# A change to a kernel

A Trainium2 kernel in raw Bass. Each change is traced through the code before it is run; then its result is given, and at the end why.

## The inputs

From the reference program:

~~~python
D_MODEL = 2048
BATCH = 1
SEQ = 512
DEPTH = 1
MIX_WIDTH = D_MODEL
ATTN_WIDTH = D_MODEL // 2
CONV_WIDTH = MIX_WIDTH - ATTN_WIDTH
DIFF_HEAD_DIM = 64
N_DIFF_HEADS = ATTN_WIDTH // (2 * DIFF_HEAD_DIM)
DIFF_V_DIM = 2 * DIFF_HEAD_DIM
Q_BLOCK = 128
CONV_K = 3
IN_COLS = 3 * ATTN_WIDTH + 3 * CONV_WIDTH
PEER_HEADS = 8
PEER_N_KEYS = 128
PEER_N_EXPERTS = PEER_N_KEYS * PEER_N_KEYS
PEER_QUERY_DIM = 256
PEER_HALF = PEER_QUERY_DIM // 2
PEER_TOPK = 16
TOKEN_BLOCK = 128
EPS = 1e-6
kernel_name = "hymba_diffattn_shortconv_peer"
_drawn_inputs = setup_inputs
def setup_inputs(seed: int = 0) -> dict:
    key = jax.random.key(seed)
    ks = jax.random.split(key, 17)
    def nrm(k, shape, scale):
        return jax.random.normal(k, shape, jnp.float32) * scale
    return {
        "x": nrm(ks[0], (BATCH, SEQ, D_MODEL), 1.0),
        "attn_norm_g": 1.0 + nrm(ks[1], (DEPTH, D_MODEL), 0.02),
        "w_in": nrm(ks[2], (DEPTH, D_MODEL, IN_COLS), D_MODEL ** -0.5),
        "q_norm_g": 1.0 + nrm(ks[3], (DEPTH, DIFF_HEAD_DIM), 0.02),
        "k_norm_g": 1.0 + nrm(ks[4], (DEPTH, DIFF_HEAD_DIM), 0.02),
        "lambda_q1": nrm(ks[5], (DEPTH, DIFF_HEAD_DIM), 0.1),
        "lambda_k1": nrm(ks[6], (DEPTH, DIFF_HEAD_DIM), 0.1),
        "lambda_q2": nrm(ks[7], (DEPTH, DIFF_HEAD_DIM), 0.1),
        "lambda_k2": nrm(ks[8], (DEPTH, DIFF_HEAD_DIM), 0.1),
        "subln_g": 1.0 + nrm(ks[9], (DEPTH, DIFF_V_DIM), 0.02),
        "conv_w": nrm(ks[10], (DEPTH, CONV_K, CONV_WIDTH), CONV_K ** -0.5),
        "w_out": nrm(ks[11], (DEPTH, MIX_WIDTH, D_MODEL), MIX_WIDTH ** -0.5),
        "ffn_norm_g": 1.0 + nrm(ks[12], (DEPTH, D_MODEL), 0.02),
        "peer_w_q": nrm(ks[13], (DEPTH, D_MODEL, PEER_HEADS * PEER_QUERY_DIM), D_MODEL ** -0.5),
        "peer_subkeys": nrm(ks[14], (DEPTH, PEER_HEADS, 2, PEER_N_KEYS, PEER_HALF), PEER_HALF ** -0.5),
        "peer_u": nrm(ks[15], (DEPTH, PEER_N_EXPERTS, D_MODEL), D_MODEL ** -0.5),
        "peer_v": nrm(ks[16], (DEPTH, PEER_N_EXPERTS, D_MODEL), 0.5),
    }
def setup_inputs(seed=0):
    import zlib
    import numpy as np
    out = dict(_drawn_inputs(seed))
    spreads = {}
    factors = {'k_norm_g': 3.005, 'lambda_q1': 156.227, 'subln_g': 2.811, 'ffn_norm_g': 2.93}
    for name, (base, spread) in spreads.items():
        noise = np.random.default_rng([zlib.crc32(name.encode()), seed]).standard_normal(out[name].shape)
        drawn = base * np.exp(spread * noise) if base else spread * noise
        out[name] = __import__('jax').numpy.asarray(drawn.astype(out[name].dtype))
    for name, factor in factors.items():
        out[name] = (out[name] * factor).astype(out[name].dtype)
    return out
~~~

## The kernel

This version passes the check below. Parts that the changes do not touch are left out, as marked.

~~~python
from contextlib import ExitStack
import math
import concourse.bass as bass
from concourse import mybir
F32 = mybir.dt.float32
F32R = mybir.dt.float32r
U32 = mybir.dt.uint32
ALU = mybir.AluOpType
ACT = mybir.ActivationFunctionType
AX = mybir.AxisListType
P = 128
SEQ = 512
D = 2048
KT = D // P
TB = SEQ // P
# ... lines 16 to 23 left out
PEER_HEADS = 8
N_KEYS = 128
N_EXPERTS = N_KEYS * N_KEYS
HALF = 128
TOPK = 16
# ... lines 29 to 38 left out
RING = 8
# ... lines 40 to 46 left out
LATE_AHEAD = RING // 2
# ... lines 48 to 108 left out
def dots_of(tile):
    return one_or_two_behind(tile, DOTS_CAUGHT_UP)
# ... lines 111 to 129 left out
def decoder_layer(nc, x, attn_norm_g, w_in, q_norm_g, k_norm_g, lambda_q1, lambda_k1, lambda_q2, lambda_k2,
                  subln_g, conv_w, w_out, ffn_norm_g, peer_w_q, peer_subkeys, peer_u, peer_v, out):
    ctx = ExitStack()
    with ctx:
        def sb(name, shape, dt=F32):
            return ctx.enter_context(nc.sbuf_tensor(name, shape, dt))
# ... lines 136 to 197 left out
        v_ring = [at(f"v_ring{i}", 8 * i if i < 4 else 112 + 8 * i, [P, D]) for i in range(RING)]
# ... lines 199 to 216 left out
            return nc.alloc_sbuf_tensor_at(name, shape, dt, offset=taken[0] - size)
        seg_rows = [nc.alloc_sbuf_tensor_at("near_rows", [P, D], F32, offset=late), far_rows]
        seg_turned = [nc.alloc_sbuf_tensor_at("near_turned", [P, QUADS, KT, QUAD], F32, offset=late + 8 * KB), far_turned]
        half_rows = [nc.alloc_sbuf_tensor_at(f"half_rows{i}", [P, D // HALVES], F32, offset=late + 4 * KB * i) for i in range(2)]
        half_rows.append(at("half_rows2", 124, [P, D // HALVES]))
        half_turned = [nc.alloc_sbuf_tensor_at(f"half_turned{i}", [P, QUADS, KT // HALVES, QUAD], F32,
                                               offset=late + 8 * KB + 4 * KB * i) for i in range(2)]
        half_turned.append(at("half_turned2", 140, [P, QUADS, KT // HALVES, QUAD]))
        wo0_hi = nc.alloc_sbuf_tensor_at("wo0_hi", [P, QUARTER, CHUNK], F32R, offset=late)
        wo0_lo = nc.alloc_sbuf_tensor_at("wo0_lo", [P, QUARTER, CHUNK], F32R, offset=late + 8 * KB)
        wq_late_hi = nc.alloc_sbuf_tensor_at("wq_late_hi", [P, KT, HALF], F32R, offset=late)
        wq_late_lo = nc.alloc_sbuf_tensor_at("wq_late_lo", [P, KT, HALF], F32R, offset=late + 8 * KB)
        wq_early = {(0, 0): (w_peer_first, wq_late_hi, wq_late_lo), (0, 1): (w_peer0, wq0_hi, wq0_lo),
                    (1, 0): (w_peer, wq_hi, wq_lo), (1, 1): (w_peer0, wq0_hi, wq0_lo)}
        ident = sb("ident", [P, P])
        iota16 = sb("iota16", [P, TOPK])
        token_col = sb("token_col", [P, TB])
        alibi = sb("alibi", [P, SEQ])
        vec_rows = sb("vec_rows", [N_VEC, P])
        vec = sb("vec", [P, N_VEC])
        lam_in = sb("lam_in", [P, 4, HD])
        lam_prod = sb("lam_prod", [P, HD])
        lam = sb("lam", [P, 4])
        neg_lam = sb("neg_lam", [P, 1])
        ssq = sb("ssq", [P, 2 * TB])
        rstd = sb("rstd", [P, 2 * TB])
        qk_ss = sb("qk_ss", [P, 16])
        minus_half = sb("minus_half", [P, 16])
        conv_taps = sb("conv_taps", [P, TAPS, 1])
        row_max = sb("row_max", [P, 2, 2])
        neg_max = sb("neg_max", [P, 2, 2])
        row_sum = sb("row_sum", [P, 2, 2])
        inv_sum = sb("inv_sum", [P, 2, 2])
        o_ss = sb("o_ss", [P, TB])
        rest = late_sb("rest", [P, N_KEYS])
        first_top = late_sb("first_top", [P, TB, TOPK])
        first_idx = late_sb("first_idx", [P, TB, TOPK], U32)
        half_top = sb("half_top", [P, 2, TOPK])
        half_idx = sb("half_idx", [P, 2, TOPK], U32)
        half_num = sb("half_num", [P, 2, TOPK])
        cand = late_sb("cand", [P, TOPK, TOPK])
        cand_rest = late_sb("cand_rest", [P, TOPK * TOPK])
        top = sb("top", [P, TB, TOPK])
        top_idx = sb("top_idx", [P, TOPK], U32)
        pair = sb("pair", [P, 2, TOPK], U32)
        pair_num = sb("pair_num", [P, 2, TOPK])
        pick = late_sb("pick", [P, 2, TOPK, TOPK])
        picked = sb("picked", [P, 2, TOPK])
        neg_top = sb("neg_top", [P, TB])
        gate_exps = sb("gate_exps", [P, TB, TOPK])
        gate_sum = sb("gate_sum", [P, TB])
        gate_inv = sb("gate_inv", [P, TB])
        experts = late_sb("experts", [P, TB, PEER_HEADS * TOPK], U32)
        gates = late_sb("gates", [P, TB, PEER_HEADS * TOPK])
        cells = late_sb("cells", [P, PEER_HEADS * TOPK], U32)
        a_hi = [at("a_hi0", 107, [P, 2, GRID], F32R), late_sb("a_hi1", [P, 2, GRID], F32R)]
        a_lo = [at("a_lo0", 109, [P, 2, GRID], F32R), late_sb("a_lo1", [P, 2, GRID], F32R)]
        grid_cells = late_sb("grid_cells", [P, DENSE, PEER_HEADS * TOPK], U32)
        zeros = sb("zeros", [P, GRID])
        dots0 = sb("dots0", [P, TOPK])
        gelus0 = sb("gelus0", [P, TOPK])
        acts0 = sb("acts0", [P, TOPK])
        dots = sb("dots", [P, TOPK])
        acts = sb("acts", [P, TOPK])
        def v_raw(h, b):
            return v_one[:, :] if isinstance(h, int) and h == 0 and b < 2 else v_two[b // 2 % 2][:, b % 2, :]
        def pair_of(pair, first):
            half = pair % (GROUP // 2)
            return grid_rows[pair // (GROUP // 2) % GROUP_RING][:, 2 * half:2 * half + 2, first:first + GRID]
        def products_of(pair):
            return pair_of(pair, 0)
        def gates_of(pair):
            return pair_of(pair, GRID)
        products_one = nc.dram_tensor("products_one", (N_EXPERTS * P, 1), F32, kind="Internal").ap()
        products_one_v = products_one.rearrange("(e t) o -> e (t o)", t=P)
        grid = nc.dram_tensor("grid", (N_EXPERTS * ROW, 1), F32, kind="Internal").ap()
        grid_v = grid.rearrange("(e t) o -> e (t o)", t=ROW)
        uT_all = nc.dram_tensor("uT_all", (TURNED * P, D), F32, kind="Internal").ap()
        mix_all = nc.dram_tensor("mix_all", (KT, P, SEQ), F32, kind="Internal").ap()
        x_mid = nc.dram_tensor("x_mid", (SWEPT_BLOCKS, P, D), F32, kind="Internal").ap()
        ps = ctx.enter_context(nc.psum_tensor("ps", [P, 8, CHUNK], F32))
        def turned_bank(n, t, b):
            return ps[:, b if (n, t) == (1, 1) else 4 + b, :]
        ps_dense = [ps[:, TB * i:TB * i + TB, :].rearrange("p b n -> p (b n)") for i in range(DENSE)]
        ps_pq = ps[:, 6, :]
        ps_early = {(0, 0): ps[:, 0, :], (0, 1): ps[:, 1, :], (1, 0): ps[:, 2, :], (1, 1): ps[:, 5, :]}
        ps_keysT = ps[:, 7, 0:2 * P].rearrange("p (c n) -> p c n", c=2)
        ps_key_scores = [ps[:, 7 - c, :].rearrange("p (t n) -> p t n", t=TB) for c in range(2)]
        uT_rows = [u_tile[b][:, :].rearrange("p (a k e) -> p k a e", a=QUADS, e=QUAD) for b in range(2)]
        ps_uT = [ps[:, 2 * i:2 * i + 2, :].rearrange("p b (k e) -> p (b k) e", k=4) for i in range(2)]
        const_step = sem("const_step")
        x_in = sems("x_in", TB)
        gain_in = sem("gain_in")
        vec_in = sem("vec_in")
        vec_turned = sem("vec_turned")
        lam_step = sem("lam_step")
        ssq_ready = sem("ssq_ready")
        mean_ready = sem("mean_ready")
        rstd_ready = sem("rstd_ready")
        h_ready = sem("h_ready")
        hT_ps = sem("hT_ps")
        hT_hi_ready = sem("hT_hi_ready")
        hT_ready = sem("hT_ready")
        w_in_raw = sems("w_in_raw", 2)
        w_hi_ready = sem("w_hi_ready")
        w_ready = sem("w_ready")
        w_used = sems("w_used", 3)
        proj_done = sems("proj_done", TB)
        proj_kept = sems("proj_kept", TB)
        wc_in = sems("wc_in", 2)
        wc_hi_ready = sem("wc_hi_ready")
        wc_ready = sem("wc_ready")
        wc_half_used = sem("wc_half_used")
        conv_done = sems("conv_done", 3)
        cb_kept = sem("cb_kept")
        conv_step = sem("conv_step")
        qk_normed = sem("qk_normed")
        qkT_ps = sem("qkT_ps")
        qkT_ready = sem("qkT_ready")
        scores_done = sem("scores_done")
        scores_read = sems("scores_read", 2)
        max_ready = sem("max_ready")
        exp_done = sem("exp_done")
        a_ready = sem("a_ready")
        a_turned = sems("a_turned", 2)
# ... lines 342 to 392 left out
        cells_in = sem("cells_in")
        v_in = sems("v_in", RING)
        v_used = sem("v_used")
        acts_ready = sem("acts_ready")
# ... lines 397 to 432 left out
        def _(sp):
# ... lines 434 to 599 left out
            def sweep(i, choosing, last_head=False):
                for b in range(TOPK):
# ... lines 602 to 609 left out
                    if choosing and b in WQ_LOADS:
# ... lines 611 to 624 left out
            for i in range(PEER_HEADS - 2):
                sweep(i, choosing=True)
            sp.wait_ge(wq_used, 2 * PEER_HEADS)
            load_v(0)
            sweep(PEER_HEADS - 2, choosing=False)
            sweep(PEER_HEADS - 1, choosing=False, last_head=True)
# ... lines 631 to 674 left out
        def _(pool):
# ... lines 676 to 732 left out
                pool.wait_ge(mean_ready, TB + 2 * j + 2)
                inverse_root(o_ss[:, :]).then_inc(rstd_ready, 1)
                if j < HEADS - 1:
                    pool.wait_ge(mean_ready, TB + 2 * j + 3)
                    inverse_root(qk_ss[:, :]).then_inc(rstd_ready, 1)
                    for i in range(6, HALVES_A_HEAD):
                        keep_half(j, i)
                pool.wait_ge(conv_step, 2 * j + 2)
                pool.dma_start(mix_all[HEADS + j:HEADS + j + 1].rearrange("k p t -> (k p) t"), b_sb)\
                    .then_inc(conv_stored, 16)
            store_o(HEADS - 1)
            zero_cells(5)
            pool.wait_ge(w_ready, 4 * (QKV_CHUNKS + OUT_CHUNKS))
            for n in range(6, 10):
                zero_cells(n)
            norm(1)
            pool.wait_ge(keys_used, 1)
            for n in range(10, 14):
                zero_cells(n)
            def slot(t, h, s):
                return bass.IndirectOffsetOnAxis(ap=experts[:, t, h * TOPK + s:h * TOPK + s + 1], axis=0)
            def scatters_beside(c):
                return [(h, n) for h in range(PEER_HEADS) for n in range(DENSE * TOPK)
                        if SCATTERS_FROM[h] + n * SCATTER_TILES[h] // (DENSE * TOPK) == c]
            def gather_u0(c):
                if c > 1:
                    pool.wait_ge(u_used[c % 2], c // 2)
                pool.sem_inc(past_wait, 1)
                pool.indirect_dma_start(out=u_row[c % 2][:, :], out_offset=None, in_=u_table,
                                        in_offset=slot(0, c // TOPK, c % TOPK)).then_inc(u_in[c % 2], 16)
            def gather_v0(c):
                if c > 1:
                    pool.wait_ge(v0_used[c % 2], c // 2)
                pool.sem_inc(past_wait, 1)
                pool.indirect_dma_start(out=v_row[c % 2][:, :], out_offset=None, in_=v_table,
                                        in_offset=slot(0, c // TOPK, c % TOPK)).then_inc(v0_in[c % 2], 16)
            for i in range(PEER_HEADS):
                pool.wait_ge(chosen, TB * i + 1)
                for b in range(TOPK):
                    c = TOPK * i + b
                    gather_u0(c)
                    if 0 < c <= SUMS_CAUGHT_UP:
                        gather_v0(c - 1)
                    if c >= SUMS_CAUGHT_UP:
                        gather_v0(c)
                    if c == 1:
                        for n in range(14, ZERO_DMAS):
                            zero_cells(n)
                    for h, n in scatters_beside(c):
                        if n == 0:
                            pool.wait_ge(gates_ready, 3 * h + 3)
                            pool.wait_ge(grid_done, 16 * (ZERO_DMAS + h * DENSE * TOPK))
                            pool.sem_inc(past_wait, 1)
                        d, col = n % DENSE, h * TOPK + n // DENSE
                        pool.indirect_dma_start(
                            out=grid,
                            out_offset=bass.IndirectOffsetOnAxis(ap=grid_cells[:, d, col:col + 1], axis=0),
                            in_=gates[:, 2 + d, col:col + 1], in_offset=None, compute_op=ALU.add)\
                            .then_inc(grid_done, 16)
            def fetch_product(h, s):
                col = h * TOPK + s
                pool.indirect_dma_start(
                    out=dots[:, s:s + 1], out_offset=None, in_=products_one,
                    in_offset=bass.IndirectOffsetOnAxis(ap=cells[:, col:col + 1], axis=0))\
                    .then_inc(cells_in, 16)
            def gather_v(h, s):
                c = h * TOPK + s
                ahead = RING if c < TILES - RING else LATE_AHEAD
                if c >= RING:
                    pool.wait_ge(v_used, c - ahead + 1)
                    pool.sem_inc(past_wait, 1)
                pool.indirect_dma_start(out=v_ring[s % RING][:, :], out_offset=None, in_=v_table,
                                        in_offset=slot(1, h, s)).then_inc(v_in[s % RING], 16)
            for b in range(2):
                pool.wait_ge(swept[b], TILES // 2)
            for s in range(2):
                gather_v(0, s)
            pool.wait_ge(chosen, TB * PEER_HEADS + 1)
            for b in range(2):
                pool.wait_ge(swept_stored[b], 32 * TILES // 2)
            for s in range(TOPK):
                fetch_product(0, s)
            for s in range(2, RING):
                gather_v(0, s)
            for h in range(PEER_HEADS):
                if h < PEER_HEADS - 1:
                    pool.wait_ge(acts_ready, h + 1)
                for s in range(RING, TOPK):
                    gather_v(h, s)
                    if h < PEER_HEADS - 1:
                        fetch_product(h + 1, 2 * (s - RING))
                        fetch_product(h + 1, 2 * (s - RING) + 1)
                if h < PEER_HEADS - 1:
                    for s in range(RING):
                        gather_v(h + 1, s)
        @nc_block.scalar
        def _(act):
            def square(n, t):
                if n == 0:
                    act.wait_ge(x_in[t], 16)
                else:
                    act.wait_ge(out_added[t], OUT_CHUNKS)
                nc.scalar.activation(h_rows[:, t, :], x_rows[:, t, :], ACT.Square,
                                     accum_out=ssq[:, n * TB + t:n * TB + t + 1]).then_inc(ssq_ready, 1)
            def high(n, t):
                act.wait_ge(hT_ps, n * TB + t + 1)
                for b in range(4):
                    nc.scalar.activation(hT_hi[:, 4 * b:4 * b + 4, t * P:(t + 1) * P],
                                         turned_bank(n, t, b).rearrange("p (k t) -> p k t", k=4),
                                         ACT.Copy).then_inc(hT_hi_ready, 1)
            def split_weights(c, q, before, done):
                n = c + before
                act.wait_ge(w_in_raw[q % 2], 16 * (2 * n + q // 2 + 1))
                if isinstance(c, int) and (c, before) == (0, QKV_CHUNKS) and q < 2:
                    for x in (LEFT, RIGHT):
                        act.wait_ge(half_kept[x], 16 * QUADS * (HALF_STORES[x] + HALF_USES[x]))
                    nc.scalar.activation((wo0_hi if q == 0 else w_hi[1])[:, :, :], wo_raw0, ACT.Copy).then_inc(w_hi_ready, 1)
                    return
                act.wait_ge(*((w_used[q - 2], n + 1) if q >= 2 else (w_used[2], n) if q == 0 else (done[TB - 1], c)))
                nc.scalar.activation(w_hi[q % 2][:, :, :], w_raw[q % 2][:, :, :], ACT.Copy).then_inc(w_hi_ready, 1)
            def split_wi(c, q):
                split_weights(c, q, 0, proj_done)
            def keep_qkv(c):
                for t in (0, 2):
                    act.wait_ge(proj_done[t], c + 1)
                    nc.scalar.activation(qkv[:, t, bass.ds(c * CHUNK, CHUNK)], ps[:, t, :], ACT.Copy)\
                        .then_inc(proj_kept[t], 1)
            def split_wc(j, p):
                act.wait_ge(wc_in[p % 2], 16 * (PIECES // 2 * j + p // 2 + 1))
                before_j, before = (j, p - PIECE_RING) if p >= PIECE_RING else (j - 1, p + PIECE_RING)
                if not (isinstance(before_j, int) and before_j < 0):
                    act.wait_ge(*((wc_half_used, PIECES // 2 * before_j + before // 2 + 1) if before % 2 == 0
                                  else (conv_done[before // 2], before_j + 1)))
                nc.scalar.activation(wc_hi[:, p % PIECE_RING, :, :], wc_raw[p % 2][:, :, :], ACT.Copy)\
                    .then_inc(wc_hi_ready, 1)
            chunks = QKV_CHUNKS
            square(0, 0)
            square(0, 1)
            high(0, 0)
            split_wi(0, 0)
            square(0, 2)
            high(0, 1)
            square(0, 3)
            split_wi(0, 1)
            high(0, 2)
            high(0, 3)
            act.wait_ge(lam_step, 1)
            nc.scalar.activation(lam[:, 2:4], lam[:, 0:2], ACT.Exp).then_inc(lam_step, 1)
            with act.Fori(0, chunks - 1) as c:
                split_wi(c, 2)
                split_wi(c, 3)
                split_wi(c + 1, 0)
                keep_qkv(c)
                split_wi(c + 1, 1)
            split_wi(chunks - 1, 2)
            split_wi(chunks - 1, 3)
            act.wait_ge(seg_stored[FAR], 16 * QUADS * FAR_QKV)
# ... lines 890 to 996 left out
                raw, part, _ = wq_early[h, c] if early else (w_peer, wq_hi, None)
                nc.scalar.activation(part[:, :, :], raw[:, :, :], ACT.Copy).then_inc(wq_hi_ready, 1)
            act.wait_ge(seg_stored[NEAR], 16 * QUADS * NEAR_STORES)
            split_wq(0, 0, early=True)
            for t in range(3):
                if t == 2:
                    act.wait_ge(seg_stored[FAR], 16 * QUADS * FAR_TURNED)
                square(1, t)
            high(1, 0)
            high(1, 1)
            square(1, 3)
            for t in range(2, TB):
                high(1, t)
            def queries_out(h, c):
                act.wait_ge(wq_used, 2 * h + c + 1)
                nc.scalar.activation(pqT[:, c, :], ps_early.get((h, c), ps_pq), ACT.Copy).then_inc(pqT_ready, 1)
                if c == 0:
                    act.wait_ge(keys_used, h + 1)
                    nc.scalar.activation(keysT[:, :, :], ps_keysT, ACT.Copy).then_inc(keysT_ready, 1)
            def key_scores_out(h, halves=range(2)):
                act.wait_ge(key_scores_read, TB * h)
                for c in halves:
                    act.wait_ge(key_scores_ps, 2 * h + c + 1)
                    nc.scalar.activation(key_scores[:, c, :, :], ps_key_scores[c], ACT.Copy)\
                        .then_inc(key_scores_ready, 1)
            def exp_gates(h, t):
                act.wait_ge(top_ready, TB * h + t + 1)
                nc.scalar.activation(gate_exps[:, t, :], top[:, t, :], ACT.Exp, bias=neg_top[:, t:t + 1],
                                     accum_out=gate_sum[:, t:t + 1]).then_inc(gates_exp, 1)
            act.wait_ge(h_ready, 2 * TB)
            split_wq(0, 1, early=True)
            queries_out(0, 0)
            split_wq(1, 0, early=True)
            key_scores_out(0, [0])
            queries_out(0, 1)
            split_wq(1, 1, early=True)
            key_scores_out(0, [1])
            exp_gates(0, 0)
            queries_out(1, 0)
            exp_gates(0, 1)
            def split_u(i, b, half):
                tile = TOPK * i + b
                if half == 0:
                    act.wait_ge(uT_half0_ps, tile + 1)
                if turned_before(tile):
                    if half == 0:
                        act.wait_ge(u_tile_in[tile % 2], 16 * (tile // 2 + 1))
                    nc.scalar.activation(uT_hi[half][:, :, :].rearrange("p k (a e) -> p k a e", a=QUADS),
                                         uT_rows[tile % 2][:, 8 * half:8 * half + 8, :, :], ACT.Copy).then_inc(uT_hi_ready[half], 1)
                    return
                if half == 1:
                    act.wait_ge(uT_half1_ps[b % 2], turned_by_pe(b % 2, tile + 1))
                nc.scalar.activation(uT_hi[half][:, :, :], ps_uT[half], ACT.Copy).then_inc(uT_hi_ready[half], 1)
            def gelu0(c):
                act.wait_ge(u_used[c % 2], c // 2 + 1)
                nc.scalar.activation(gelus0[:, c % TOPK:c % TOPK + 1], dots0[:, c % TOPK:c % TOPK + 1],
                                     ACT.Gelu).then_inc(gelu0_done, 1)
                if c % TOPK == 0:
                    act.wait_ge(gates_ready, 3 * (c // TOPK) + 1)
                act.wait_ge(gelu0_done, c + 1)
                nc.scalar.activation(acts0[:, c % TOPK:c % TOPK + 1], gelus0[:, c % TOPK:c % TOPK + 1], ACT.Copy,
                                     scale=gates[:, 0, c:c + 1]).then_inc(acts0_done, 1)
            def sweep(i, querying, choosing, last=False):
                for b in range(TOPK):
                    more = not (last and b == TOPK - 1)
                    if last and b == 1:
                        act.wait_ge(wq_used, 2 * PEER_HEADS)
                        split_v(0, 0, 0)
                    first = i == 0 and b == 0
                    if more:
                        split_u(i, b + 1, 0)
                    if i == 0 and b == 1:
                        exp_gates(0, 3)
                        key_scores_out(1)
                    if first:
                        act.wait_ge(swept[0], 1)
                        split_u(i, b + 1, 1)
                    act.wait_ge(swept[b % 2], TOPK // 2 * i + b // 2 + 1)
                    if i > 0 or b > 1:
                        act.wait_ge(swept_stored[b % 2], 32 * (TOPK // 2 * i + b // 2))
                    nc.scalar.activation(products[b % 2][:, :], ps[:, 4 + b % 2, 0:SWEPT], ACT.Gelu)\
                        .then_inc(swept_kept[b % 2], 1)
                    act.wait_ge(swept_kept[b % 2], TOPK // 2 * i + b // 2 + 1)
                    rows = bass.ds(i * TOPK * P + b * P, P)
                    act.dma_start(products_one_v[rows, :], products[b % 2][:, 0:P])\
                        .then_inc(swept_stored[b % 2], 16)
                    act.dma_start(grid_v[rows, 0:GRID], products[b % 2][:, P:SWEPT])\
                        .then_inc(swept_stored[b % 2], 16)
                    if last and b == TOPK - 2:
                        split_pair(0, 0)
                    if more and not first:
                        split_u(i, b + 1, 1)
                    for n in dots_of(TOPK * i + b):
                        gelu0(n)
                    if querying and b in SPLIT_WQ:
                        split_wq(i + 2, SPLIT_WQ.index(b))
                    if querying and b in QUERIES_OUT:
                        queries_out(i + 2, QUERIES_OUT.index(b))
                    if choosing and b % 4 == 3:
                        exp_gates(i + 1, b // 4)
                if querying:
                    key_scores_out(i + 2)
            def split_v(h, b, c):
                if isinstance(h, int) and h == 0 and b < 2:
                    act.wait_ge(v_one_in, 16 * (b + 1))
                elif b // 2 % 2 == 0:
                    act.wait_ge(v_two_in[0], 16 * (TOPK // GROUP * h + b // GROUP))
                else:
                    act.wait_ge(v_two_in[1], 16 * (TOPK // GROUP * h + b // GROUP + 1))
                nc.scalar.activation(v_hi[b % 2][:, :], v_raw(h, b), ACT.Copy).then_inc(v_hi_ready, 1)
            def split_pair(pair, i):
                act.wait_ge(weights_ready, pair + 1)
                nc.scalar.activation(a_hi[i % 2][:, :, :], products_of(i), ACT.Copy).then_inc(a_hi_ready, 1)
            split_u(0, 0, 0)
            queries_out(1, 1)
            split_u(0, 0, 1)
            exp_gates(0, 2)
            for i in range(PEER_HEADS - 2):
                sweep(i, querying=True, choosing=True)
            sweep(PEER_HEADS - 2, querying=False, choosing=True)
            sweep(PEER_HEADS - 1, querying=False, choosing=False, last=True)
            def dense(h, first, last):
                for b in range(TOPK):
                    pair = TOPK // 2 * h + b // 2
                    ahead = not (last and b >= TOPK - 2)
                    if not (first and b == 0):
                        if first and b == 1:
                            for n in range(2):
                                act.wait_ge(swept[n], TILES // 2)
                        if not (first and b < 2):
                            act.wait_ge(v_tile_used, TOPK * h + b - 1)
                        split_v(h, b, None)
                    if first and b == 2:
                        act.wait_ge(u_used[1], TILES // 2)
                        split_pair(1, 1)
                        gelu0(TILES - 1)
                    if ahead and b % 2 == 1 and not (first and b == 1):
                        split_pair(pair + 1, (b // 2 + 1) % 4)
            dense(0, first=True, last=False)
            with act.Fori(1, PEER_HEADS - 1) as h:
                dense(h, first=False, last=False)
            dense(PEER_HEADS - 1, first=False, last=True)
        @nc_block.vector
        def _(dve):
            v = nc.vector
            steps = Steps(dve, dve_step)
            link, done = steps.link, steps.done
            def past():
                dve.sem_inc(past_wait, 1)
            def mean(n, t):
                i = n * TB + t
                dve.wait_ge(ssq_ready, i + 1)
                v.tensor_scalar(rstd[:, i:i + 1], ssq[:, i:i + 1], 1.0 / D, EPS, ALU.mult, ALU.add)\
                    .then_inc(mean_ready, 1)
            def scale(n, t):
                i = n * TB + t
                dve.wait_ge(rstd_ready, n * HEAD_MEANS + i + 1)
                if t == 0:
                    dve.wait_ge(gain_in, 16 * (n + 1))
                v.scalar_tensor_tensor(out=h_rows[:, t, :], in0=x_rows[:, t, :], scalar=rstd[:, i:i + 1],
                                       in1=gains[n], op0=ALU.mult, op1=ALU.mult).then_inc(h_ready, 1)
            def low(n, t):
# ... lines 1159 to 1228 left out
            for i in range(2):
                link(v.tensor_tensor(lam_prod[:, :], lam_in[:, 2 * i, :], lam_in[:, 2 * i + 1, :], ALU.mult))
# ... lines 1231 to 1237 left out
            link(v.tensor_scalar(vec[:, V_Q:V_Q + 1], vec[:, V_Q:V_Q + 1], HD ** -0.5, None, ALU.mult))
            v.tensor_scalar(vec[:, V_SUB:V_SUB + 1], vec[:, V_SUB:V_SUB + 1], 1.0 - LAM_INIT, None, ALU.mult)\
# ... lines 1240 to 1280 left out
            def norm_qk(j, part):
                rows = [qkv[:, :, bass.ds(i * ATTN + j * P, P)] for i in range(2)]
                if part == 1:
# ... lines 1284 to 1286 left out
                    for i in range(2):
                        v.tensor_tensor(qk_n[:, i, :].rearrange("p (t c d) -> p t c d", t=TB, c=2),
                                        rows[i].rearrange("p t (c d) -> p t c d", c=2),
                                        qk_ss[:, 8 * i:8 * i + 8].rearrange("p (t c) -> p t c", c=2).unsqueeze(3)
                                        .to_broadcast([P, TB, 2, HD]), ALU.mult).then_inc(qk_normed, 1)
                    return
                done(v.tensor_tensor(sq[:, 0, :].rearrange("p (t n) -> p t n", t=TB), rows[0], rows[0], ALU.mult))
                link(v.tensor_tensor(sq[:, 1, :].rearrange("p (t n) -> p t n", t=TB), rows[1], rows[1], ALU.mult))
                link(v.reduce_sum(qk_ss[:, :], sq[:, :, :].rearrange("p a (g d) -> p (a g) d", d=HD), axis=AX.X))
                v.tensor_scalar(qk_ss[:, :], qk_ss[:, :], 1.0 / HD, EPS, ALU.mult, ALU.add).then_inc(mean_ready, 1)
# ... lines 1297 to 1306 left out
            def head(j, last):
                split_wc(j, 3)
                done(v.tensor_scalar(alibi[:, :], alibi[:, :], 0.5, None, ALU.mult))
# ... lines 1310 to 1313 left out
                def biased(qb):
# ... lines 1315 to 1324 left out
                    v.tensor_scalar(neg_max[:, qb % 2, :], row_max[:, qb % 2, :], -1.0, None, ALU.mult)\
                        .then_inc(max_ready, 1)
                def combined(qb):
# ... lines 1328 to 1330 left out
                    link(v.tensor_tensor(inv_sum[:, i, 1:2], inv_sum[:, i, 1:2], neg_lam[:, :], ALU.mult))
                    link(v.tensor_scalar(probs[:, i, 1, 0:n], probs[:, i, 1, 0:n], inv_sum[:, i, 1:2], None, ALU.mult))
                    past()
                    v.scalar_tensor_tensor(out=probs[:, i, 0, 0:n], in0=probs[:, i, 0, 0:n],
                                           scalar=inv_sum[:, i, 0:1], in1=probs[:, i, 1, 0:n],
                                           op0=ALU.mult, op1=ALU.add).then_inc(a_ready, 1)
# ... lines 1337 to 1363 left out
                v.tensor_scalar(o_ss[:, :], o_ss[:, :], 1.0 / VD, EPS, ALU.mult, ALU.add).then_inc(mean_ready, 1)
# ... lines 1365 to 1368 left out
                v.tensor_tensor(o_n.rearrange("p (t n) -> p t n", t=TB),
                                ps[:, 7, :].rearrange("p (t n) -> p t n", t=TB),
                                o_ss[:, :].unsqueeze(2).to_broadcast([P, TB, VD]), ALU.mult).then_inc(o_normed, 1)
# ... lines 1372 to 1380 left out
                v.tensor_tensor(conv_u, ps[:, 1, :], c_sb, ALU.mult).then_inc(conv_step, 1)
                dve.wait_ge(conv_step, 2 * j + 1)
                link(v.tensor_scalar(conv_y, conv_u, conv_taps[:, 2, :], None, ALU.mult))
                for lag in (1, 2):
                    past()
                    link(v.scalar_tensor_tensor(out=conv_y[:, lag:], in0=conv_u[:, 0:SEQ - lag],
                                                scalar=conv_taps[:, 2 - lag, :], in1=conv_y[:, lag:],
                                                op0=ALU.mult, op1=ALU.add))
                dve.wait_ge(cb_kept, 2 * j + 2)
                v.tensor_tensor(b_sb, conv_y, b_sb, ALU.mult).then_inc(conv_step, 1)
# ... lines 1391 to 1468 left out
            def choose_pairs(t, part, first=None):
                if part == 0:
                    tops, index = (half_top[:, 0, :], half_idx[:, 0, :]) if first is None else first
                    v.tensor_scalar(half_num[:, 0, :], index, float(N_KEYS), None, ALU.mult)\
# ... lines 1473 to 1478 left out
                else:
                    next8(top[:, t, :], top_idx, cand_rest[:, :])
                    v.tensor_scalar(neg_top[:, t:t + 1], top[:, t, 0:1], -1.0, None, ALU.mult).then_inc(top_ready, 1)
            def choose_experts(unit, t, cols, part):
# ... lines 1483 to 1490 left out
                else:
                    dve.wait_ge(key_scores_read, unit + 1)
                    link(v.tensor_tensor(pick[:, :, :, :], pick[:, :, :, :],
                                         half_num[:, :, :].unsqueeze(2).to_broadcast([P, 2, TOPK, TOPK]), ALU.mult))
# ... lines 1495 to 1508 left out
            def choose_gates(h):
# ... lines 1510 to 1512 left out
                v.tensor_tensor(gates[:, :, cols], gate_exps[:, :, :],
                                gate_inv[:, :].unsqueeze(2).to_broadcast([P, TB, TOPK]), ALU.mult)\
                    .then_inc(gates_ready, 1)
                dve.wait_ge(chosen, TB * h + TB)
                for d in range(DENSE):
                    v.tensor_scalar(grid_cells[:, d, cols], experts[:, 2 + d, cols], float(ROW),
                                    token_col[:, 2 + d:3 + d], ALU.mult, ALU.add).then_inc(gates_ready, 1)
# ... lines 1520 to 1554 left out
            def dot(c):
                b = c % TOPK
                dve.wait_ge(u_in[c % 2], 16 * (c // 2 + 1))
                v.tensor_tensor_reduce(out=u_row[c % 2][:, :], in0=u_row[c % 2][:, :], in1=h_rows[:, 0, :],
                                       scale=1.0, scalar=0.0, op0=ALU.mult, op1=ALU.add,
                                       accum_out=dots0[:, b:b + 1]).then_inc(u_used[c % 2], 1)
            def add(c):
# ... lines 1562 to 1565 left out
                v.scalar_tensor_tensor(out=x_rows[:, 0, :], in0=v_row[c % 2][:, :], scalar=acts0[:, b:b + 1],
                                       in1=x_rows[:, 0, :], op0=ALU.mult, op1=ALU.add)\
                    .then_inc(v0_used[c % 2], 1)
                dve.wait_ge(v0_used[c % 2], c // 2 + 1)
            def sweep(i, querying, choosing, last=False):
                for b in range(TOPK):
                    c = TOPK * i + b
                    split_first = choosing and turned_before(c + 1) and (b % 4 == 2 or i == PEER_HEADS - 2)
# ... lines 1574 to 1577 left out
                    if choosing:
                        choose(i + 1, b, 0)
                    if last and b == TOPK - 1:
                        weigh_pair(1)
                    elif c > 1 and not split_first:
                        split_u(c + 1, 0)
                    if last and b == TOPK - 2:
                        weigh_pair(0)
                    second_first = choosing and b == 2
                    if second_first:
                        choose(i + 1, b, 1)
                        split_u(c + 1, 1)
                    for n in dots_of(c):
                        dot(n)
                    if choosing and not second_first:
                        choose(i + 1, b, 1)
                    if querying and b in WQ_LOW:
                        split_wq(i + 2, *WQ_LOW[b])
                    if c > 1 and not second_first and not (last and b == TOPK - 1):
                        split_u(c + 1, 1)
                    if last and b == TOPK - 2:
                        rest_pair(0)
                    for n in sums_of(c):
                        add(n)
                    if i > 0 and b == 0:
                        choose_gates(i)
                    if last and b == 0:
                        dve.wait_ge(chosen, TB * PEER_HEADS)
                        v.tensor_scalar(cells[:, :], experts[:, 1, :], float(P),
                                        token_col[:, 0:1], ALU.mult, ALU.add).then_inc(chosen, 1)
                    if last and b == 1:
                        rest_v(0, 0)
            def rest_v(c, b):
                dve.wait_ge(v_hi_ready, c + 1)
                v.tensor_tensor(v_lo[b % 2][:, :], v_raw(c // TOPK, b), v_hi[b % 2][:, :].bitcast(F32),
                                ALU.subtract).then_inc(v_lo_ready, 1)
            def weigh_pair(pair):
                dve.wait_ge(group_in[pair // 2 % GROUP_RING], 16 * (pair // 2 // GROUP_RING + 1))
                v.tensor_tensor(products_of(pair), products_of(pair), gates_of(pair), ALU.mult)\
                    .then_inc(weights_ready, 1)
            def rest_pair(pair):
                dve.wait_ge(a_hi_ready, pair + 1)
                v.tensor_tensor(a_lo[pair % 2][:, :, :], products_of(pair), a_hi[pair % 2][:, :, :].bitcast(F32),
                                ALU.subtract).then_inc(a_lo_ready, 1)
            t = TB - 1
            split_u(1, 0)
            for part in range(2):
                choose_half(t, 1, part)
            split_u(1, 1)
            for part in range(2):
                choose_pairs(t, part, (first_top[:, t, :], first_idx[:, t, :]))
            choose_experts(t, t, bass.ds(0, TOPK), 0)
            split_u(2, 0)
            choose_experts(t, t, bass.ds(0, TOPK), 1)
            choose_gates(0)
            for i in range(PEER_HEADS - 2):
                sweep(i, querying=True, choosing=True)
            sweep(PEER_HEADS - 2, querying=False, choosing=True)
            sweep(PEER_HEADS - 1, querying=False, choosing=False, last=True)
            def weigh(h):
                dve.wait_ge(cells_in, 16 * TOPK * (h + 1))
                if h > 0:
                    dve.wait_ge(v_used, TOPK * h)
                    past()
                v.tensor_tensor(acts[:, :], dots[:, :], gates[:, 1, h * TOPK:(h + 1) * TOPK], ALU.mult)\
                    .then_inc(acts_ready, 1)
                dve.wait_ge(acts_ready, h + 1)
            def accumulate(c):
                h, s = c // TOPK, c % TOPK
                if c == 0:
                    dve.wait_ge(x_in[1], 48)
                if s == 0:
                    weigh(h)
                dve.wait_ge(v_in[s % RING], 16 * (2 * h + s // RING + 1))
                if c > 0:
                    past()
                    dve.wait_ge(v_used, c)
                past()
                v.scalar_tensor_tensor(out=x_one[:, :], in0=v_ring[s % RING][:, :], scalar=acts[:, s:s + 1],
                                       in1=x_one[:, :], op0=ALU.mult, op1=ALU.add).then_inc(v_used, 1)
            def added(tile):
                return min(TILES, max(0, (tile - FIRST_ADDED) * TILES // (TILES - 1 - FIRST_ADDED)))
            def dense():
                rest_v(1, 1)
                dot(TILES - 1)
                rest_v(2, 2)
                rest_pair(1)
                add(TILES - 1)
                weigh_pair(2)
                for tile in range(3, TILES):
                    pair, b = tile // 2, tile % TOPK
                    rest_v(tile, b)
                    if tile < TILES - 2 and b % 2 == 0:
                        weigh_pair(pair + 1)
                    if tile < TILES - 2 and b % 2 == 1:
                        rest_pair(pair + 1)
                    for c in range(added(tile), added(tile + 1)):
                        accumulate(c)
            dense()
            for d in range(DENSE):
                dve.wait_ge(x_in[2 + d], 48)
                for m in range(TB):
                    cols = slice(m * CHUNK, (m + 1) * CHUNK)
                    dve.wait_ge(dense_done, TB * d + m + 1)
                    v.tensor_tensor(x_end[d][:, cols], ps_dense[d][:, cols], x_end[d][:, cols], ALU.add)\
                        .then_inc(x_end_ready, 1)
        @nc_block.tensor
        def _(pe):
            mm, turn = nc.tensor.matmul, nc.tensor.transpose
            def turn_rows(n, t):
                pe.wait_ge(h_ready, n * TB + t + 1)
                for b in range(4):
                    if (n, t) == (1, 1):
                        pe.wait_ge(out_added[b], OUT_CHUNKS)
                    elif t > 0:
                        pe.wait_ge(hT_ready, 4 * (n * TB + (0 if (n, t) == (1, 2) else t - 1)) + b + 1)
                    for k in range(4 * b, 4 * b + 4):
                        last = turn(turned_bank(n, t, b)[:, (k % 4) * P:(k % 4 + 1) * P],
                                    h_rows[:, t, k * P:(k + 1) * P], ident[:, :])
                last.then_inc(hT_ps, 1)
            def split_products(out, a_hi, a_lo, b_hi, b_lo, first, last):
                mm(out, a_hi, b_hi, start=first, stop=False)
                mm(out, a_lo, b_hi, start=False, stop=False)
                return mm(out, a_hi, b_lo, start=False, stop=last)
            def quarter_of(c, q, t, order, w_lo, source_hi, source_lo, finished, kept):
                if q == 0 and not (isinstance(c, int) and c == 0):
# ... lines 1704 to 2010 left out
~~~

## The check

Each version is built for the chip and then run in the instruction-level simulator with its race detector on. The run must end, and the outputs must be finite and agree with the reference within bounds. A version can fail by a data race, a semaphore race, a deadlock, NaN or inf, wrong values, a read of memory that it has not written, or a refusal by the build. The simulator fills memory that was never written with NaN and refuses most reads of bytes that still belong to an earlier tile.

## Change 1, to the kernel above

~~~diff
--- before.py
+++ after.py
@@ -276,7 +276,7 @@
         dots0 = sb("dots0", [P, TOPK])
         gelus0 = sb("gelus0", [P, TOPK])
         acts0 = sb("acts0", [P, TOPK])
-        dots = sb("dots", [P, TOPK])
+        dots = [sb(f"dots_{i}", [P, TOPK]) for i in range(2)]
         acts = sb("acts", [P, TOPK])
         def v_raw(h, b):
             return v_one[:, :] if isinstance(h, int) and h == 0 and b < 2 else v_two[b // 2 % 2][:, b % 2, :]
@@ -792,7 +792,7 @@
             def fetch_product(h, s):
                 col = h * TOPK + s
                 pool.indirect_dma_start(
-                    out=dots[:, s:s + 1], out_offset=None, in_=products_one,
+                    out=dots[h % 2][:, s:s + 1], out_offset=None, in_=products_one,
                     in_offset=bass.IndirectOffsetOnAxis(ap=cells[:, col:col + 1], axis=0))\
                     .then_inc(cells_in, 16)
             def gather_v(h, s):
@@ -814,17 +814,16 @@
                 fetch_product(0, s)
             for s in range(2, RING):
                 gather_v(0, s)
-            for h in range(PEER_HEADS):
-                if h < PEER_HEADS - 1:
-                    pool.wait_ge(acts_ready, h + 1)
-                for s in range(RING, TOPK):
+            for s in range(RING, TOPK):
+                gather_v(0, s)
+                fetch_product(1, 2 * (s - RING))
+                fetch_product(1, 2 * (s - RING) + 1)
+            for h in range(1, PEER_HEADS):
+                pool.wait_ge(acts_ready, h)
+                for s in range(TOPK):
                     gather_v(h, s)
                     if h < PEER_HEADS - 1:
-                        fetch_product(h + 1, 2 * (s - RING))
-                        fetch_product(h + 1, 2 * (s - RING) + 1)
-                if h < PEER_HEADS - 1:
-                    for s in range(RING):
-                        gather_v(h + 1, s)
+                        fetch_product(h + 1, s)
         @nc_block.scalar
         def _(act):
             def square(n, t):
@@ -1639,7 +1638,7 @@
                 if h > 0:
                     dve.wait_ge(v_used, TOPK * h)
                     past()
-                v.tensor_tensor(acts[:, :], dots[:, :], gates[:, 1, h * TOPK:(h + 1) * TOPK], ALU.mult)\
+                v.tensor_tensor(acts[:, :], dots[h % 2][:, :], gates[:, 1, h * TOPK:(h + 1) * TOPK], ALU.mult)\
                     .then_inc(acts_ready, 1)
                 dve.wait_ge(acts_ready, h + 1)
             def accumulate(c):
~~~

### Trace

1. Diff by hunk.
 - Allocation: `dots` becomes two `[P, TOPK]` F32 tensors, `dots_0` and `dots_1`, each 64 bytes per partition.
 - `fetch_product`: the destination becomes `dots[h % 2][:, s:s + 1]`; `cells_in` is still one semaphore, +16 per fetch.
 - Pool tail loop: the waits `acts_ready >= h + 1` for h = 0..6 become `acts_ready >= h` for h = 1..7. The fetches for head 1 go beside `gather_v(0, 8..15)`, two per step. For h >= 1, `fetch_product(h + 1, s)` follows `gather_v(h, s)` for every s from 0 to 15.
 - `weigh`: reads `dots[h % 2]`.

2. Allocation and operands. Growth is 64 bytes per partition. The DVE operand `dots[h % 2][:, :]` is an SBUF F32 `[128, 16]` tile, the same kind as before, and the indirect destination is still one F32 column. Head h writes all 16 columns of `dots[h % 2]` under the same parity that `weigh(h)` reads. The hunk leaves no stale use of a bare `dots` in the printed lines.

3. Are all fetches still issued, once each? Head 0: the loop `for s in range(TOPK): fetch_product(0, s)`. Head 1: s - RING runs 0..7, columns 0,1 up to 14,15. Heads 2..7: issued in outer trips h = 1..6, s = 0..15. Trip h = 7 issues none. The total is 8 * 16 = 128 fetches, and `cells_in` ends at 2048 = 16 * 16 * 8, the last value `weigh(7)` waits for.

4. Gather order. c runs 0..127 in the old order: 0,1, 2..7, 8..15, 16..31 and so on. Each ring slot c % 8 is freed by `pool.wait_ge(v_used, c - ahead + 1)`: c = 8 waits for 1, c = 16 for 9, c = 119 for 112, and c = 120 (ahead 4) for 117. `accumulate(c - 8)` is the last reader of the slot and is covered each time. `v_in` waits are unaltered.

5. Could the tail loop hang? `weigh(1)` needs head 1's fetches, the last issued after `gather_v(0, 15)` with v_used >= 8; DVE reaches 16 before `weigh(1)`. Generally, head h's last fetch follows v_used >= 16h - 8, and `weigh(h)` comes at v_used = 16h. `acts_ready >= h` is raised by `weigh(h - 1)`, already past by then. No cycle appears.

6. Overwrite of a half still being read. `fetch_product(h + 1, s)` writes `dots[(h + 1) % 2]`, last read by `weigh(h - 1)`. In trip h the line `pool.wait_ge(acts_ready, h)` holds Pool until that read has completed. For head 1 the half `dots_1` has no earlier reader. The double buffer is sound as storage.

7. Does the shared counter still tell the heads apart? `weigh(h)` does `dve.wait_ge(cells_in, 16 * TOPK * (h + 1))`. Formerly head h + 1's fetches came after `acts_ready >= h + 1`, raised only after that wait had passed, so no later increment could count toward it.
 Head 0 now: the wait is for 256. Head 1's first fetch has no `acts_ready` wait in front of it, which looks like a mix. But `gather_v(0, 8)` precedes it on Pool and waits v_used >= 1; v_used is first raised by `accumulate(0)`, which DVE runs after `weigh(0)`. Head 0 is therefore still separated.

8. Head 1: the wait is for 512. `fetch_product(1, 14)` and `(1, 15)` are issued after `gather_v(0, 15)`, that is v_used >= 8. Pool then passes `acts_ready >= 1`, `gather_v(1, 0)` waits v_used >= 9, and `fetch_product(2, 0)` is issued at once. `gather_v(1, s)` waits v_used >= 9 + s, so s = 0..7 needs only 9..16.
 DVE reaches `weigh(1)` after `accumulate(15)`, at v_used = 16. So eight fetches of head 2, 128 increments, may be issued before `weigh(1)`'s wait passes. Only `gather_v(1, 8)`, needing 17, stands behind `weigh(1)`.

9. Is there any wait that head 1's fetches have landed before head 2's go out? Between `fetch_product(1, 15)` and `fetch_product(2, 0)` Pool waits only on `acts_ready` and `v_used`. These follow `weigh(0)` and accumulates fed by `v_in`, none of which depends on head 1's `cells_in` increments. Sharing the Pool queue does not keep these counts apart: the Trainium skill (DMA: Bandwidth & Descriptors) says nothing orders DMAs across the 16 engines, and that with two DMAs in flight on one semaphore the later one's engine completions can fill the earlier count.

10. Consequence in numbers: up to 640 increments can be outstanding or done against a wait for 512. If `fetch_product(1, 15)` lacks one of its 16 while `fetch_product(2, 0)` has delivered one, the count is 512 and `weigh(1)` goes on. It then reads `dots_1[:, 15]` while that write is unordered with it. `dots_1` has not been written before, so unlanded bytes there would be fill; later heads would read values two heads old.

11. Middle and last. Head 4: `fetch_product(5, 0)` goes out at v_used >= 57, while `weigh(4)` waits for 1280 at v_used 64; the same mixing. Head 6: trip 6 issues head 7's fetches from v_used >= 89, before `weigh(6)` at 96. Head 7: no later fetches exist, and its wait for 2048 needs every increment. So heads 1 to 6 are exposed.

12. Weighing. Storage, slots, counts and progress hold. The fault is the single `cells_in`: its waits at 512 through 1792 can be met by different sets of DMA increments, because the old `acts_ready` gate between successive heads has moved back by one head. The unordered read of `dots` follows from the same fault, but the ambiguous wait comes first. Wrong numbers or fill would need a particular completion order, while the ambiguity is in the order structure itself. The forecast is a semaphore race on `cells_in`, first at `weigh(1)`.

Verdict before the run: it fails with a semaphore race (chance of passing: 10 in 100).

### Result

The version failed with a semaphore race.

~~~text
SemaphoreRace: DVE (I-12295) waits for semaphore $229 cells_in >= 512, which can be met by Pool (I-4209) (incremented it to 496), Pool (I-4212) (incremented it to 512) and also by Pool (I-4269) (incremented it to 624), Pool (I-4277) (incremented it to 640): on hardware the wait may pass after either.
~~~

## Trying a fix

Steps 8 to 10 found this fault: DVE's wait for cells_in >= 512 is `weigh(1)`, the increments to 496 and 512 fit head 1's last two fetches, and those to 624 and 640 fit the seventh and eighth of head 2's. A repair must order each head's increments after the previous head's. A Pool wait supplies that without another semaphore.

~~~diff
--- before.py
+++ after.py
@@ -821,4 +821,5 @@
             for h in range(1, PEER_HEADS):
                 pool.wait_ge(acts_ready, h)
+                pool.wait_ge(cells_in, 16 * TOPK * (h + 1))
                 for s in range(TOPK):
                     gather_v(h, s)
~~~

In trip h, Pool has issued exactly 16 * TOPK * (h + 1) increments and now waits for all of them before head h + 1 is fetched. Later increments therefore follow those that `weigh(h)` counts, for heads 1 to 6; head 7 has none after it. The wait needs only issued DMAs, so it adds no cycle. Two halves and early fetches stay, with no new space or semaphore. A hidden race elsewhere is the remaining risk. Chance of passing: 91 in 100.

The patched version passed the check.

The run confirms that one line ends the ambiguity and hides no second fault; the patched version was not run on a chip. It cures the fault and keeps both halves of `dots`. "A repair must order each head's increments" overstates it: one semaphore per parity would also separate them. Given up: trip h's gathers also wait for head h's fetches. In trip 7 the wait guards no later fetch and could be left out.

## Why change 1 failed

A wait for a count is safe from an uncounted increment that is ordered after the wait, or after the increments that the wait counted. Before the change, `pool.wait_ge(acts_ready, h + 1)` gave the first order, since `weigh(h)` raises `acts_ready` only once its own count has passed. A chip could be harmed too: `weigh(1)` could read a column of `dots_1` that has not landed. That outcome was not run.

The trace in hindsight. The forecast was right, and by the right cause; steps 8 and 9 decided it, and both hold in substance.

Step 8 has one inexact clause: "DVE reaches `weigh(1)` after `accumulate(15)`, at v_used = 16". `weigh` waits on `cells_in` before `v_used`, so the count wait can begin at 15; the bound of eight stands.

Step 11's exposure of heads 2 to 6 follows from the code, but the message names only the wait for 512. The unordered read of `dots` was not reported by itself. The patched version still has both halves and passes, which bears out step 6: the storage was sound and the count was not.

To carry over. When double-buffering moves DMA issue ahead of the consumer's release, check the completion semaphore as well as the storage: if batches still share one counter, a later batch's increments can meet the earlier batch's wait, unless they are ordered after that wait or after the increments that it counts.
